# A change to a kernel

A Trainium2 kernel in raw Bass. Each change is traced through the code before it is run; then its result is given, and at the end why.

## The inputs

From the reference program:

~~~python
D_MODEL = 1024
BATCH = 1
SEQ = 256
DEPTH = 1
DEC_BATCH = 1
DEC_SEQ = 1024
PAST_LEN = 512
GRID_W = 64
HEAD_DIM = 64
N_Q_HEADS = 8
N_KV_HEADS = 2
Q_GROUP = N_Q_HEADS // N_KV_HEADS
ATTN_Q_W = N_Q_HEADS * HEAD_DIM
ATTN_KV_W = N_KV_HEADS * HEAD_DIM
Q_BLOCK = 128
ROPE_THETA = 10000.0
DN_HEADS = 8
DN_DK = 64
DN_DV = 64
DN_QK_W = DN_HEADS * DN_DK
DN_V_W = DN_HEADS * DN_DV
DN_CONV = 5
DN_CHUNK = 64
D_FF = -(-8 * D_MODEL // (3 * 256)) * 256
EPS = 1e-6
IN_WIDTHS = (ATTN_Q_W, ATTN_KV_W, ATTN_KV_W, DN_QK_W, DN_QK_W, DN_V_W, DN_V_W,
             2 * DN_HEADS, 2 * DN_HEADS, D_MODEL, D_MODEL)
IN_W = sum(IN_WIDTHS)
kernel_name = 'hybrid_gqa_gdn_prefix_diffusion_step'
_drawn_inputs = setup_inputs
def setup_inputs(seed: int = 0) -> dict:
    key = jax.random.key(seed)
    ks = jax.random.split(key, 32)
    nrm = lambda k, shape, s: jax.random.normal(k, shape, jnp.float32) * s
    dt = jax.random.uniform(ks[13], (DEPTH, 2, DN_HEADS), jnp.float32, 0.001, 0.1)
    return {
        'x_prompt': nrm(ks[0], (BATCH, SEQ, D_MODEL), 1.0),
        'x_sample': nrm(ks[1], (DEC_BATCH, DEC_SEQ, D_MODEL), 1.0),
        'cache_k': nrm(ks[2], (DEC_BATCH, DEPTH, PAST_LEN, N_KV_HEADS, HEAD_DIM), 1.0),
        'cache_v': nrm(ks[3], (DEC_BATCH, DEPTH, PAST_LEN, N_KV_HEADS, HEAD_DIM), 1.0),
        'state_fwd': nrm(ks[4], (DEC_BATCH, DEPTH, DN_HEADS, DN_DK, DN_DV), 0.1),
        'state_bwd': nrm(ks[5], (DEC_BATCH, DEPTH, DN_HEADS, DN_DK, DN_DV), 0.1),
        'c': nrm(ks[6], (DEC_BATCH, D_MODEL), 1.0),
        'c_ctx': nrm(ks[7], (D_MODEL,), 1.0),
        'w_ada': nrm(ks[8], (DEPTH, D_MODEL, 6 * D_MODEL), 0.5 * D_MODEL ** -0.5),
        'b_ada': nrm(ks[9], (DEPTH, 6 * D_MODEL), 0.02),
        'norm1_g': 1.0 + nrm(ks[10], (DEPTH, D_MODEL), 0.1),
        'w_in': nrm(ks[11], (DEPTH, D_MODEL, IN_W), D_MODEL ** -0.5),
        'q_norm_g': 1.0 + nrm(ks[12], (DEPTH, HEAD_DIM), 0.1),
        'k_norm_g': 1.0 + nrm(ks[14], (DEPTH, HEAD_DIM), 0.1),
        'conv_w': nrm(ks[15], (DEPTH, DN_CONV, 2 * DN_QK_W + DN_V_W), DN_CONV ** -0.5),
        'a_log': jnp.log(jax.random.uniform(ks[16], (DEPTH, 2, DN_HEADS), jnp.float32, 1.0, 16.0)),
        'dt_bias': jnp.log(jnp.expm1(dt)),
        'dn_norm_g': 1.0 + nrm(ks[17], (DEPTH, DN_DV), 0.1),
        'w_pa': nrm(ks[18], (DEPTH, ATTN_Q_W, D_MODEL), ATTN_Q_W ** -0.5),
        'w_pb': nrm(ks[19], (DEPTH, DN_V_W, D_MODEL), DN_V_W ** -0.5),
        'w_o': nrm(ks[20], (DEPTH, D_MODEL, D_MODEL), D_MODEL ** -0.5),
        'norm2_g': 1.0 + nrm(ks[21], (DEPTH, D_MODEL), 0.1),
        'w_gate': nrm(ks[22], (DEPTH, D_MODEL, D_FF), D_MODEL ** -0.5),
        'w_up': nrm(ks[23], (DEPTH, D_MODEL, D_FF), D_MODEL ** -0.5),
        'w_down': nrm(ks[24], (DEPTH, D_FF, D_MODEL), D_FF ** -0.5),
    }
def setup_inputs(seed=0):
    import zlib
    import numpy as np
    out = dict(_drawn_inputs(seed))
    spreads = {}
    factors = {'cache_k': 8.0,
     'cache_v': 8.0,
     'state_fwd': 8.0,
     'state_bwd': 28.817,
     'q_norm_g': 8.0,
     'dn_norm_g': 5.401}
    for name, (base, spread) in spreads.items():
        noise = np.random.default_rng([zlib.crc32(name.encode()), seed]).standard_normal(out[name].shape)
        drawn = base * np.exp(spread * noise) if base else spread * noise
        out[name] = jnp.asarray(drawn.astype(out[name].dtype))
    for name, factor in factors.items():
        out[name] = (out[name] * factor).astype(out[name].dtype)
    return out
~~~

## The kernel

This version passes the check below. Parts that the changes do not touch are left out, as marked.

~~~python
from contextlib import ExitStack
import numpy as np
import concourse.bass as bass
from concourse import mybir
F32 = mybir.dt.float32
F32R = mybir.dt.float32r
I32 = mybir.dt.int32
ACT = mybir.ActivationFunctionType
ALU = mybir.AluOpType
AX_X = mybir.AxisListType.X
P = 128
D = 1024
KT = D // P
CTX, LAT = 256, 1024
T = CTX + LAT
NT = T // P
GN = 320
# ... lines 18 to 30 left out
PADDED = T + 8
HT = T // 2
# ... lines 33 to 41 left out
def ada_and_norm(nc, io, keep, h_hi, h_lo):
    with ExitStack() as ctx:
        sb = lambda n, s, d=F32: ctx.enter_context(nc.sbuf_tensor(n, s, d))
        sem = lambda n: ctx.enter_context(nc.semaphore(n))
# ... lines 46 to 61 left out
        x_in = [sem(f"x_in{i}") for i in range(NT)]
# ... lines 63 to 234 left out
def split_product(nc, out, w_hi, w_lo, a_hi, a_lo, ks, first=True, last=True):
    for n, k in enumerate(ks):
        for q, (w, a) in enumerate(((w_hi, a_hi), (w_hi, a_lo), (w_lo, a_hi))):
            ins = nc.tensor.matmul(out, w(k), a(k), start=(first and n == 0 and q == 0), stop=(last and n == len(ks) - 1 and q == 2))
    return ins
def in_projection(nc, io, keep, tab, h_hi, h_lo):
    with ExitStack() as ctx:
        sb = lambda n, s, d=F32: ctx.enter_context(nc.sbuf_tensor(n, s, d))
        sem = lambda n: ctx.enter_context(nc.semaphore(n))
        ROWS, DR0 = NT * NH, CONV_TILES + 1
        raw, whi, wlo = keep["w_raw"], keep["w_hi"], keep["w_lo"]
# ... lines 246 to 263 left out
        ps = [ctx.enter_context(nc.psum_tensor(f"proj_ps{i}", [P, 512], F32)) for i in range(8)]
# ... lines 265 to 271 left out
        w_in = keep["w_in_sems"]
        stored = [sem("stored0"), sem("stored1")]
# ... lines 274 to 280 left out
        rows_done, squared, summed, rooted, inverse, rows_scaled, v_rows, cols_done, cols_out = (
            sem(n) for n in ("rows_done", "squared", "summed", "rooted", "inverse", "rows_scaled", "v_rows", "cols_done", "cols_out"))
# ... lines 283 to 348 left out
        def evacuate(copy, g, t, p, conv, done):
            pieces = segments(g * GN, (g + 1) * GN) if conv else [(g * GN, (g + 1) * GN, 0)]
            src = ps[4 * p + g] if conv else ps[g]
# ... lines 352 to 367 left out
        def _(act):
            cp = lambda o, s: nc.scalar.activation(o, s, ACT.Copy)
            def split_hi(t, p, arrivals, wait=True):
# ... lines 371 to 457 left out
        def _(dve):
# ... lines 459 to 494 left out
            def split_lo(t, p, wait=True):
# ... lines 496 to 499 left out
            def conv(i, first):
                for p in range(2):
# ... lines 502 to 515 left out
                    for c in range(CONV):
                        src = padded[:, p, c:c + PADDED - 4]
# ... lines 518 to 532 left out
            def scaled(j):
# ... lines 534 to 567 left out
        def _(pe):
# ... lines 569 to 624 left out
            def cols(j, n):
# ... lines 626 to 629 left out
                for m in range(4):
                    src = qn(j)[:, m * P:(m + 1) * P] if n == 0 else tile[:, j % 2, m * P:(m + 1) * P]
# ... lines 632 to 658 left out
def delta_scan(nc, io, keep, tab, h_hi, h_lo):
    with ExitStack() as ctx:
        sb = lambda n, s, d=F32: ctx.enter_context(nc.sbuf_tensor(n, s, d))
        sem = lambda n: ctx.enter_context(nc.semaphore("d_" + n))
# ... lines 663 to 669 left out
        XB = sb("x_base", [P, 2, NH, P], F32R)
# ... lines 671 to 674 left out
        XX = sb("x_inv", [P, 2, 2, H4, P], F32R)
# ... lines 676 to 684 left out
        A = [ctx.enter_context(nc.psum_tensor(f"bank_A{e}", [P, 512], F32)) for e in range(2)]
# ... lines 686 to 701 left out
        LV = list(range(4, LEVELS))
# ... lines 703 to 709 left out
        half = lambda h: slice(64 * (h % 2), 64 * (h % 2) + 64)
# ... lines 711 to 755 left out
        def _(sp):
            def load_kq(u):
                src = io["delta_t"][tile(u)][:, 1024:2048].rearrange("p (t n) -> p t n", t=2)
                sp.dma_start(kq[:, u % 4], src).then_inc(kq_in[u % 4], 16)
            def load_kv(u):
                src = io["delta_t"][tile(u)][:, 0:1024].rearrange("p (t n) -> p t n", t=2)
                sp.dma_start(kv[:, u % 2], src).then_inc(kv_in[u % 2], 16)
            def load_rows(u):
                for c in range(2):
                    if has(u - 2):
                        sp.wait_ge(e["a_out"], a_index["k", u - 2, c, 1] + 1)
                    src = io["g_rows"][u % 2, tile(u), 4 * c:4 * c + 4].rearrange("h n -> (h n)").partition_broadcast(P)
# ... lines 768 to 787 left out
            def store(u):
                sp.wait_ge(e["o_ready"], u + 1)
                sp.dma_start(io["o_rows"][u % 2, tile(u)], ost[:, u % 2]).then_inc(o_stored[u % 2], 16)
# ... lines 791 to 870 left out
        def _(pool):
# ... lines 872 to 891 left out
            def body(u):
                if has(u - 1):
                    decayed(u - 1)
                if has(u + 1):
                    k = u + 1
                    for c in range(2):
                        pool.wait_ge(e["a_out"], a_index["k", k, c, 1] + 1)
                        if has(u - 1):
                            pool.wait_ge(e["a_ps"], a_index["y", u - 1, LV[-1], c] + 1)
                        nc.gpsimd.tensor_tensor(NI[:, k % 2, c], NTf[:, k % 4, c], idn(keep["ident"][:]), ALU.add).then_inc(e["ni_ready"], 1)
                if has(u + 3):
                    k = u + 3
                    for c in range(2):
                        pool.wait_ge(e["exp_ready"], 2 * k + c + 1)
                        nc.gpsimd.tensor_tensor(DT[:, k % 2, c], DT[:, k % 2, c], idn(keep["tri"][:, k % 2]), ALU.mult).then_inc(e["di_ready"], 1)
                    for c in range(2):
                        pool.wait_ge(e["di_ready"], 2 * k + c + 1)
                        if has(u - 1):
                            pool.wait_ge(e["a_ps"], a_index["r", u - 1, c] + 1)
                        nc.gpsimd.tensor_tensor(NTf[:, k % 4, c], DT[:, k % 2, c], idn(keep["offdiag"][:]), ALU.mult).then_inc(e["ds_ready"], 1)
                        pool.wait_ge(e["ds_ready"], 2 * k + c + 1)
                        nc.gpsimd.tensor_tensor(NTf[:, k % 4, c], NTf[:, k % 4, c], col(k, NEGB_AT + 4 * c, 4).unsqueeze(2).to_broadcast([P, H4, P]), ALU.mult).then_inc(e["nb_ready"], 1)
# ... lines 914 to 916 left out
        def _(act):
            def split_hi(t):
# ... lines 919 to 946 left out
            def body(u):
                for i, lv in enumerate(LV):
                    fill(u, 3 * i)
                    for c in range(2):
                        if has(u):
                            act.wait_ge(e["z_ps"], z_index[u, lv, c] + 1)
                            nc.scalar.activation(XX[:, c].rearrange("p t h i -> p t (h i)"), BC[c][:], ACT.Copy).then_inc(e["x_ready"], 1)
                        fill(u, 3 * i + 1 + c)
                    if has(u + 1) and lv == LV[1]:
                        inverse_pair(u + 1)
                    if has(u + 3) and lv in (LV[1], LV[2]):
                        decay(u + 3, lv - LV[1])
                for s in range(3 * len(LV), SLOTS):
                    fill(u, s)
# ... lines 961 to 963 left out
        def _(dve):
            def split_lo(t):
# ... lines 966 to 997 left out
            def products(k, c):
                dve.wait_ge(e["nb_ready"], 2 * k + c + 1)
                n, d = NTf[:, k % 4, c], DT[:, k % 2, c]
                for odd in range(2):
                    a = a_index["k", k, c, odd]
                    ps = A[a % 2][:].rearrange("p (h t i) -> p h t i", h=2, t=2)
# ... lines 1004 to 1033 left out
            def body(u):
                for i, lv in enumerate(LV):
                    if has(u):
                        for c in range(2):
                            a = a_index["y", u, lv, c]
                            dve.wait_ge(e["a_ps"], a + 1)
                            nc.vector.tensor_tensor(Y[:, c], bank(a), idn(keep["levels"][:, lv - LV[0], u % 2]), ALU.mult).then_inc(e["a_out"], 1)
                    if has(u - 1):
                        recur(u - 1, REC_AT[lv])
                    if has(u + 1) and i < 2:
                        diagonal(u + 1, BASE_ROWS[2 * i])
                        diagonal(u + 1, BASE_ROWS[2 * i + 1])
                    fill(u, 3 * i)
                    for c in range(2):
                        if has(u + 2) and (lv, c) in K_AT:
                            products(u + 2, K_AT[lv, c])
                        fill(u, 3 * i + 1 + c)
                for c in range(2):
                    if has(u):
                        a = a_index["r", u, c]
                        dve.wait_ge(e["a_ps"], a + 1)
                        nc.vector.tensor_tensor(Y[:, c], bank(a), idn(keep["ident"][:]), ALU.add).then_inc(e["a_out"], 1)
                    if has(u - 1) and c == 0:
                        recur(u - 1, 3)
                    fill(u, 3 * len(LV) + c)
                for c in range(2):
                    if has(u):
                        dve.wait_ge(e["xr_ps"], 2 * u + c + 1)
                        nc.vector.tensor_tensor(WT[:, c], bankB(c), XX[:, c, 1].bitcast(F32), ALU.add).then_inc(e["w_ready"], 1)
                    if has(u - 1) and c == 0:
                        recur(u - 1, 4)
                    fill(u, 3 * len(LV) + 2 + c)
# ... lines 1066 to 1072 left out
        def _(pe):
# ... lines 1074 to 1079 left out
            def fill(u, s):
                for t, g, lo, hi in pieces[u, s]:
# ... lines 1082 to 1088 left out
                    for i in range(lo, hi):
                        k, part = divmod(i, 3)
# ... lines 1091 to 1095 left out
            def recur(u, c):
                if c in (0, 2):
                    operand, done = ((kT, "ks_ps"), None, (qT, "qs_ps"))[c]
# ... lines 1099 to 1135 left out
            def body(u):
                for i, lv in enumerate(LV):
                    src = (lambda x, c, m: XB[:, x, 4 * c + m]) if lv == LV[0] else (lambda x, c, m: XX[:, c, x, m])
# ... lines 1139 to 1197 left out
def gate_and_keys(nc, io, keep, K2, Vs, Qh, Ql):
    with ExitStack() as ctx:
        sb = lambda n, s, d=F32: ctx.enter_context(nc.sbuf_tensor(n, s, d))
        sem = lambda n: ctx.enter_context(nc.semaphore(n))
# ... lines 1202 to 1217 left out
        of = sb("o_fwd", [P, NT, 512])
# ... lines 1219 to 1224 left out
        z_in, z_act, added, squared, summed, small, scaled, o_turned, gated = (
            sem(n) for n in ("z_in", "z_act", "o_added", "o_squared", "o_summed", "o_small", "o_scaled", "o_turned", "o_gated_s"))
        o_in = [sem(f"o_in{j}") for j in range(5)]
# ... lines 1228 to 1329 left out
        def _(act):
            cp = lambda o, s: nc.scalar.activation(o, s, ACT.Copy)
# ... lines 1332 to 1374 left out
        def _(dve):
# ... lines 1376 to 1420 left out
            dve.wait_ge(summed, NT)
# ... lines 1422 to 1425 left out
            for g in range(2):
                for j0 in range(0, KTILES, 4):
# ... lines 1428 to 1430 left out
                    nc.vector.tensor_tensor(low, t_ps[n % 2][64:128, 0:w], low.bitcast(F32), ALU.subtract).then_inc(k_lo, 1)
                    n += 1
            for c in range(2):
                dve.wait_ge(q_hi, c + 1)
                nc.vector.tensor_tensor(flat(Ql[:, 0, 4 * c:4 * c + 4]), q_ps(1 + c), flat(Qh[:, 0, 4 * c:4 * c + 4]).bitcast(F32), ALU.subtract).then_inc(q_lo, 1)
# ... lines 1436 to 1438 left out
def attend(nc, io, keep, w, K2, Vs, Qh, Ql):
    with ExitStack() as ctx:
        sb = lambda n, s, d=F32: ctx.enter_context(nc.sbuf_tensor("t_" + n, s, d))
# ... lines 1442 to 1449 stand in the diff
        for t, _, _ in UNITS:
            base.append(base[-1] + per_unit(t))
        NP_ = base[-1]
        first_of = [base[4 * t] for t in range(len(TILES))]
# ... lines 1454 to 1477 left out
        names = ("gain_in q_in q_rows q_raw q_squared q_mean q_root q_step dup_done q_hi q_lo scores_done block_maxed neg_max "
                 "exp_done t_done hi_ready lo_ready pv_done inv_ready diag_ready wide_ps wide_ready low_ready sum_ready out_ready").split()
        e = {n: sem(n) for n in names}
        stored = [sem(f"stored{n}") for n in range(2)]
        block = ctx.enter_context(nc.Block())
        flat = lambda a: a.rearrange("p h d -> p (h d)")
        QS = [6 if r else 2 for _, _, _, r in TILES]
# ... lines 1485 to 1499 stand in the diff
        def block_of(x):
            u = unit_of[x]
            k = x - base[u]
            return u, k // 3, k % 3
        def freed_by(x):
            u, _, b = block_of(x)
            return base[u] + 2 * b + 2 if TILES[UNITS[u][0]][3] else base[u] + 1
# ... lines 1507 to 1510 left out
        def exps_slice(u, a, j):
            if TILES[UNITS[u][0]][3]:
                x = base[u] + 3 * a + j // 4
                return pf[:, x % SLOTS, (j % 4) * P:(j % 4) * P + P]
            return pf[:, base[u] % SLOTS, a * CTX + j * P:a * CTX + j * P + P]
        @block.sync
        def _(sp):
            sp.dma_start(qg[:], io["q_gain"]).then_inc(e["gain_in"], 16)
            def load(t):
                row, _, _, rotary = TILES[t]
                if t > 1:
                    sp.wait_ge(e["q_rows"], t - 1)
                sp.dma_start(qin[:], io["proj_t"][0:4, :, row * P:(row + 1) * P].rearrange("m p n -> p m n")).then_inc(e["q_in"], 16)
                if rotary:
                    if t > 1:
                        sp.wait_ge(e["q_step"], steps_to(t))
                    sp.dma_start(rt[:], io["rope_tiles"][row - 2:row - 1].rearrange("o p a d -> p (o a) d")).then_inc(e["q_in"], 16)
            def store(t):
# ... lines 1529 to 1553 stand in the diff
            def m_bank(freed, count):
                if m_last:
                    pe.wait_ge(*m_last.pop())
                m_last.append((freed, count))
# ... lines 1558 to 1569 left out
            def scores(x):
                u, a, b = block_of(x)
                t, g, pr = UNITS[u]
                _, key0, _, rotary = TILES[t]
# ... lines 1574 to 1610 left out
            def body(p):
                if p + LEAD < NP_:
                    scores(p + LEAD)
                if 0 <= p < NP_:
                    turn(p)
                if 0 <= p - LAG < NP_:
                    values(p - LAG)
                for u in units_at(p - 1, inv_at):
                    wide(u)
                for t in prep_at(p, 1):
                    rows(t)
                for t in prep_at(p, 14):
                    twice(t, 0)
                for t in prep_at(p, 16):
                    twice(t, 1)
            positions(body)
        @block.scalar
        def _(act):
            cp = lambda o, s: nc.scalar.activation(o, s, ACT.Copy)
# ... lines 1630 to 1643 left out
            def exps(x):
                u, a, b = block_of(x)
                rotary = TILES[UNITS[u][0]][3]
                act.wait_ge(e["neg_max"], sum(2 if TILES[UNITS[v][0]][3] else 1 for v in range(u)) + a + 1)
# ... lines 1648 to 1655 left out
            def exps_hi(p):
# ... lines 1657 to 1659 left out
                cp(ph[:, p % HL], t_ps[p % 2][:]).then_inc(e["hi_ready"], 1)
            def output_low(u):
# ... lines 1662 to 1664 left out
                cp(flat(tmp[:]), o_ps[64:128, 0:256]).then_inc(e["low_ready"], 1)
            def body(p):
                if 0 <= p + EARLY < NP_:
                    exps(p + EARLY)
                if 0 <= p < NP_:
                    exps_hi(p)
                for u in units_at(p, done_at):
                    output_low(u)
                for t in prep_at(p, 1):
                    raw(t)
                for t in prep_at(p, 4):
                    root(t)
                for t in prep_at(p, 14):
# ... lines 1678 to 1686 stand in the diff
            positions(body)
        @block.gpsimd
        def _(pool):
            over_heads = lambda a: a.unsqueeze(1).to_broadcast([P, NH, HD])
# ... lines 1691 to 1696 left out
            def queries(t):
                rotary, n = TILES[t][3], steps_to(t)
                pick = lambda a, at: a.rearrange("p h (x i) -> p h x i", x=2)[:, :, :, at:at + 16]
                sin = lambda part: rt[:, 1].rearrange("p (x i) -> p x i", x=2)[:, :, 16 * part:16 * part + 16].unsqueeze(1).to_broadcast([P, NH, 2, 16])
# ... lines 1701 to 1712 left out
                for part in range(2):
                    nc.gpsimd.tensor_tensor(pick(qt[:], 16 * part), pick(q1[:], 16 - 16 * part), sin(part), ALU.mult).then_inc(e["q_step"], 1)
# ... lines 1715 to 1721 left out
            def output(u):
# ... lines 1723 to 1725 left out
                if t >= 2:
                    pool.wait_ge(stored[t % 2], 16 * (t // 2))
                nc.gpsimd.tensor_tensor(oT[:, t % 2, 2 * g + pr], u_[:, u % 2], invb[:, u % 2], ALU.mult).then_inc(e["out_ready"], 1)
            def body(p):
                for u in units_at(p, inv_at):
                    diagonal(u)
                for u in units_at(p, done_at):
                    output(u)
                for t in prep_at(p, 2):
# ... lines 1735 to 1743 stand in the diff
            positions(body)
        @block.vector
        def _(dve):
            def mean(t):
# ... lines 1748 to 1751 left out
            def queries_lo(t, c):
                dve.wait_ge(e["q_hi"], 2 * t + c - 1)
                nc.vector.tensor_tensor(flat(Ql[:, t % 3, 4 * c:4 * c + 4]), m_ps[:], flat(Qh[:, t % 3, 4 * c:4 * c + 4]).bitcast(F32), ALU.subtract).then_inc(e["q_lo"], 1)
            def maximum(x):
                u, a, b = block_of(x)
                dve.wait_ge(e["scores_done"], x + 1)
                if TILES[UNITS[u][0]][3]:
# ... lines 1759 to 1766 left out
            def exps_lo(p):
# ... lines 1768 to 1770 left out
                nc.vector.tensor_tensor(pl[:, p % HL], t_ps[p % 2][:], ph[:, p % HL].bitcast(F32), ALU.subtract).then_inc(e["lo_ready"], 1)
# ... lines 1772 to 1793 left out
            def body(p):
                if p + LEAD < NP_:
                    maximum(p + LEAD)
                if 0 <= p < NP_:
                    exps_lo(p)
                for u in units_at(p, done_at):
                    output_sum(u)
                for u in units_at(p, inv_at):
                    inverse(u)
                for u in units_at(p - 1, inv_at):
                    widened(u)
                for t in prep_at(p, 3):
                    mean(t)
                for t in prep_at(p, 14):
                    queries_lo(t, 0)
                for t in prep_at(p, 16):
                    queries_lo(t, 1)
            positions(body)
def attention(nc, io, keep, w, weights, merge):
    with ExitStack() as ctx:
# ... lines 1814 to 1820 left out
        w["o_hi"], w["o_lo"] = sb(merge, "o_hi", [P, KT, HT], F32R), sb(merge, "o_lo", [P, KT, HT], F32R)
        w["x1a"] = sb(merge, "x1_first", [P, KT, HT])
        attend(nc, io, keep, w, K2, Vs, Qh, Ql)
HJ = HT // P
def half_segments(half, lo, hi):
    return [(a - half * HT, b - half * HT, s) for a, b, s in segments(half * HT + lo, half * HT + hi)]
def mix_out(nc, io, keep, w, x1, h_hi, h_lo):
    with ExitStack() as ctx:
        tag = "m_"
        sb = lambda n, s, d=F32: ctx.enter_context(nc.sbuf_tensor(tag + n, s, d))
        sem = lambda n: ctx.enter_context(nc.semaphore(tag + n))
        raw, whi, wlo = w["raw"], w["hi"], w["lo"]
        ring = sb("o_and_norm", [P, 4, HT])
        o_hi, o_lo, x1a = w["o_hi"], w["o_lo"], w["x1a"]
        m_hi = sb("merged_hi", [P, KT, HT], F32R)
        m_lo = sb("merged_lo", [P, KT, HT], F32R)
# ... lines 1837 to 1848 stand in the diff
        x1s = (x1a, x1)
        mod, mod_s = keep["mod"], keep["mod_scale"]
        cp = lambda o, s: nc.scalar.activation(o, s, ACT.Copy)
        groups = lambda p, a: ps[p][:, a:a + 2, 0:GN]
        two = lambda a: a.rearrange("p (g n) -> p g n", g=2)
        tok = lambda s: slice(s * HT, (s + 1) * HT)
# ... lines 1855 to 1870 stand in the diff
                    sp.wait_ge(e["m_lo"], n - 1)
                sp.dma_start(gate[:, n % 2, 0], io["proj_t"][10 + t, :, tok(s)]).then_inc(g_in[n % 2], 16)
                sp.dma_start(gate[:, n % 2, 1], io["proj_t"][18 + t, :, tok(s)]).then_inc(g_in[n % 2], 16)
            for n in range(2):
                load_gates(n)
            for u in range(2, NU):
                s, t = u // N, u % N
                sp.wait_ge(e["lo"], u - 1)
                sp.dma_start(raw[:, u % 2], io["w_mix"][t]).then_inc(w_in[u % 2], 16)
                if t < KT and t >= 2:
# ... lines 1881 to 1891 stand in the diff
                    sp.wait_ge(e["x1_ready"], t + 1)
                    sp.dma_start(io["x1_t"][t], x1a[:, t]).then_inc(e["x_out"], 16)
            for p in range(2):
                sp.wait_ge(e["lo"], NU - 1 + p)
                sp.dma_start(raw[:, p], io["w_up"][p]).then_inc(w["up_in"][p], 16)
            sp.wait_ge(e["x_out"], 16 * KT)
        @block.gpsimd
        def _(pool):
            for n in range(2 * KT):
                pool.wait_ge(e["weighted"], 2 * n + 2)
                nc.gpsimd.tensor_tensor(gate[:, n % 2, 0], gate[:, n % 2, 0], gate[:, n % 2, 1], ALU.add).then_inc(e["summed"], 1)
                pool.wait_ge(e["m_hi"], n + 1)
                nc.gpsimd.tensor_tensor(m_lo[:, n % KT], gate[:, n % 2, 0], m_hi[:, n % KT].bitcast(F32), ALU.subtract).then_inc(e["m_lo"], 1)
        @block.scalar
        def _(act):
            def split_hi(u):
                act.wait_ge(w_in[u % 2], 16 * (u // 2 + 1))
                if u >= 2:
# ... lines 1910 to 1918 stand in the diff
                if m >= 2:
                    act.wait_ge(e["sq_summed"], m - 1)
                nc.scalar.activation(sq[:, m % 2], x1a[:, m], ACT.Square).then_inc(e["x1_sq"], 1)
            def root():
                act.wait_ge(e["norm"], 1)
                nc.scalar.activation(rstd[:, 1], rstd[:, 0], ACT.Sqrt).then_inc(e["norm"], 1)
            def shifted(m):
                act.wait_ge(e["scaled"], m + 1)
# ... lines 1927 to 1932 stand in the diff
                    split_hi(u + 1)
                elif u:
                    act.wait_ge(w["up_in"][0], 16)
                    act.wait_ge(e["done"], NU - 1)
                    cp(whi[:, 0], raw[:, 0]).then_inc(w["up_hi"], 1)
                if t < KT:
                    n = s * KT + t
                    act.wait_ge(g_in[n % 2], 32 * (n // 2 + 1))
                    nc.scalar.activation(gate[:, n % 2], gate[:, n % 2], ACT.Sigmoid).then_inc(e["sig"], 1)
                    act.wait_ge(e["summed"], n + 1)
                    cp(m_hi[:, t], gate[:, n % 2, 0]).then_inc(e["m_hi"], 1)
                elif s == 0:
# ... lines 1945 to 1954 left out
        def _(dve):
            def split_lo(u):
                dve.wait_ge(e["hi"], u + 1)
                if u >= 2:
# ... lines 1959 to 1967 stand in the diff
                nc.vector.tensor_scalar(two(rstd[:, 0]), groups(1, 2), 1.0 / D, EPS, ALU.mult, ALU.add).then_inc(e["norm"], 1)
            def inverse():
                dve.wait_ge(e["norm"], 2)
                nc.vector.reciprocal(rstd[:, 0], rstd[:, 1]).then_inc(e["norm"], 1)
                dve.wait_ge(e["norm"], 3)
            def scaled(m):
                if m >= 2:
                    dve.wait_ge(e["h_lo"], m - 1)
                for lo, hi, seg in half_segments(0, 0, HT):
                    last = nc.vector.scalar_tensor_tensor(xs[:, m % 2, lo:hi], x1a[:, m, lo:hi], mod_s[:, 1, m, seg:seg + 1], rstd[:, 0, lo:hi], ALU.mult, ALU.mult)
                last.then_inc(e["scaled"], 1)
            def low(m):
                dve.wait_ge(e["h_hi"], m + 1)
# ... lines 1981 to 1986 stand in the diff
                    split_lo(u + 1)
                elif u:
                    dve.wait_ge(w["up_hi"], 1)
                    dve.wait_ge(e["done"], NU - 1)
                    nc.vector.tensor_tensor(wlo[:, 0], raw[:, 0], whi[:, 0].bitcast(F32), ALU.subtract).then_inc(w["up_lo"], 1)
                if s == 0 and t >= KT:
                    split_o(t)
                if NORM0 + 4 <= u < NORM0 + 4 + KT:
                    scaled(u - NORM0 - 4)
                dve.wait_ge(e["done"], u + 1)
                if t < KT:
                    n = s * KT + t
                    dve.wait_ge(e["sig"], n + 1)
                    for b in range(2):
# ... lines 2001 to 2008 stand in the diff
                    last.then_inc(e["x1_ready"], 1)
                if u == NORM0:
                    mean()
# ... lines 2012 to 2016 left out
        def _(pe):
            part = lambda a, g: lambda k: a[:, k, g * GN:(g + 1) * GN]
            of = lambda a, p: lambda k: a[:, p, k]
            def sum_of_squares(m):
                pe.wait_ge(e["x1_sq"], m + 1)
                for g in range(2):
                    last = nc.tensor.matmul(ps[1][:, 2 + g, 0:GN], keep["ones"][:], sq[:, m % 2, g * GN:(g + 1) * GN], start=(m == 0), stop=(m == KT - 1))
                last.then_inc(e["sq_summed"], 1)
            for u in range(NU):
                s, t, p = u // N, u % N, u % 2
                pe.wait_ge(e["lo"], u + 1)
                if u >= 2:
                    v = u - 2
                    if v % N < KT:
                        pe.wait_ge(e["weighted"], 2 * gated(v) + 2)
# ... lines 2032 to 2049 stand in the diff
                if u == NORM0:
                    sum_of_squares(KT - 2)
                    sum_of_squares(KT - 1)
def feed_forward(nc, io, keep, w, x1, h_hi, h_lo):
    with ExitStack() as ctx:
        sb = lambda n, s, d=F32: ctx.enter_context(nc.sbuf_tensor("f_" + n, s, d))
        sem = lambda n: ctx.enter_context(nc.semaphore("f_" + n))
        raw, whi, wlo = w["raw"], w["hi"], w["lo"]
        f_hi = sb("ff_hi", [P, FT, HT], F32R)
        f_lo = sb("ff_lo", [P, FT, HT], F32R)
        sg = sb("silu_gate", [P, 2, HT])
        hf = sb("ff_f32", [P, 2, HT])
        xs, rstd = sg[:, 0], sg[:, 1]
        ps = [ctx.enter_context(nc.psum_tensor(f"f_ps{p}", [P, 4, 512], F32)) for p in range(2)]
        names = "hi lo done sig prod f_hi f_lo y_t".split()
        E = [{n: w["up_" + n] if half == 0 and n in ("hi", "lo") else sem(f"{n}{half}") for n in names} for half in range(2)]
        W_IN = [w["up_in"], [sem(f"w_in{p}") for p in range(2)]]
        STORED = [[sem(f"stored{half}{p}") for p in range(2)] for half in range(2)]
        x1_in = [sem(f"x1_in{p}") for p in range(2)]
        x1_sq, sq_summed, norm, scaled, h_hi_new, h_lo_new = (sem(n) for n in "x1_sq sq_summed norm scaled h_hi h_lo".split())
# ... lines 2070 to 2074 left out
        cp = lambda o, s: nc.scalar.activation(o, s, ACT.Copy)
# ... lines 2076 to 2089 left out
        def _(sp):
# ... lines 2091 to 2114 left out
            def store(half, m):
                sp.wait_ge(E[half]["y_t"], m + 1)
                sp.dma_start(io["y_t"][m, :, half * HT:(half + 1) * HT], hf[:, m % 2]).then_inc(STORED[half][m % 2], 16)
# ... lines 2118 to 2146 left out
        def _(act):
            def split_hi(half, t, slot, arrivals, nk=KT, wait=True):
# ... lines 2149 to 2197 left out
        def _(dve):
            def split_lo(half, t, slot, nk=KT, wait=True):
# ... lines 2200 to 2204 left out
                nc.vector.tensor_tensor(wlo[:, slot, 0:nk], raw[:, slot, 0:nk], whi[:, slot, 0:nk].bitcast(F32), ALU.subtract).then_inc(E[half]["lo"], 1)
# ... lines 2206 to 2238 left out
            def down(half, m):
# ... lines 2240 to 2254 left out
                for g in range(2):
                    for lo, hi, seg in half_segments(half, g * GN, (g + 1) * GN):
                        src = hf[:, q, lo:hi] if half == 0 else x1[:, m, lo:hi]
# ... lines 2258 to 2264 left out
        def _(pe):
            part = lambda a, g: lambda k: a[:, k, g * GN:(g + 1) * GN]
            of = lambda a, p, k0=0: lambda k: a[:, p, k - k0]
# ... lines 2268 to 2287 left out
            def down(half, m):
# ... lines 2289 to 2291 left out
                for c, (a, b) in enumerate(PARTS):
# ... lines 2293 to 2301 left out
                    ins.then_inc(e["done"], 1)
# ... lines 2303 to 2306 left out
def merge_and_ffn(nc, io, keep, w, merge):
    with ExitStack() as ctx:
# ... lines 2309 to 2311 left out
        x1 = sb("x1_second", [P, KT, HT])
        h_hi, h_lo = sb("h2_hi", [P, KT, HT], F32R), sb("h2_lo", [P, KT, HT], F32R)
        mix_out(nc, io, keep, w, x1, h_hi, h_lo)
        merge.close()
        feed_forward(nc, io, keep, w, x1, h_hi, h_lo)
def build(nc, io):
    with ExitStack() as ctx:
        sb = lambda n, s, d=F32: ctx.enter_context(nc.sbuf_tensor(n, s, d))
        keep = {
            "ident": sb("ident_sb", [P, P]),
            "mod": sb("mod", [P, 48, 2]),
            "mod_scale": sb("mod_scale", [P, 2, KT, 2]),
            "bg": sb("beta_gate_cols", [P, NT, 32]),
            "ones": sb("ones_sb", [P, P]),
        }
# ... lines 2327 to 2333 stand in the diff
            tab = c0.enter_context(nc.sbuf_tensor("scalar_table", [P, 2, NT, SCW], F32))
            h_hi = [c0.enter_context(nc.sbuf_tensor("h_hi0", [P, KT, HT], F32R))]
            h_lo = [c0.enter_context(nc.sbuf_tensor("h_lo0", [P, KT, HT], F32R))]
            keep["w_raw"] = c0.enter_context(nc.sbuf_tensor("w_raw", [P, 2, KT, P], F32))
            keep["w_hi"] = c0.enter_context(nc.sbuf_tensor("w_hi", [P, 2, KT, P], F32R))
            keep["w_lo"] = c0.enter_context(nc.sbuf_tensor("w_lo", [P, 2, KT, P], F32R))
            with ExitStack() as c1:
                h_hi.append(c1.enter_context(nc.sbuf_tensor("h_hi1", [P, KT, HT], F32R)))
                h_lo.append(c1.enter_context(nc.sbuf_tensor("h_lo1", [P, KT, HT], F32R)))
# ... lines 2343 to 2345 left out
                ada_and_norm(nc, io, keep, h_hi, h_lo)
                in_projection(nc, io, keep, tab, h_hi, h_lo)
            with ExitStack() as c2:
# ... lines 2349 to 2351 left out
                delta_scan(nc, io, keep, tab, h_hi[0], h_lo[0])
        with ExitStack() as merge, ExitStack() as weights:
# ... lines 2354 to 2395 left out
        "w_in": tiles_of(w[:, cols]),
# ... lines 2397 to 2417 left out
    io = {n: nc.dram_tensor(f"{n}_dram", a.shape, mybir.dt.from_np(a.dtype), kind="ExternalInput").ap() for n, a in data.items()}
    for n, shape in SCRATCH.items():
        io[n] = nc.dram_tensor(n, shape, F32, kind="Internal").ap()
    for n, shape in RESULTS.items():
        io[n] = nc.dram_tensor(f"{n}_out", shape, F32, kind="ExternalOutput").ap()
# ... lines 2423 to 2428 left out
~~~

## The check

Each version is built for the chip and then run in the instruction-level simulator with its race detector on. The run must end, and the outputs must be finite and agree with the reference within bounds. A version can fail by a data race, a semaphore race, a deadlock, NaN or inf, wrong values, a read of memory that it has not written, or a refusal by the build. The simulator fills memory that was never written with NaN and refuses most reads of bytes that still belong to an earlier tile.

## Change 1, to the kernel above

~~~diff
--- before.py
+++ after.py
@@ -1442,8 +1442,7 @@
         sem = lambda n: ctx.enter_context(nc.semaphore("t_" + n))
         LEAD, EARLY, LAG = 7, 4, 2
         SBANKS, SLOTS, HL, UR = 4, 12, 3, 8
-        LATENT = [(2 + i, CTX, 3, True) for i in range(LAT // P)]
-        TILES = LATENT[:3] + [(i, 0, 1, False) for i in range(CTX // P)] + LATENT[3:]
+        TILES = [(2 + i, CTX, 3, True) for i in range(LAT // P)] + [(i, 0, 1, False) for i in range(CTX // P)]
         UNITS = [(t, g, pr) for t in range(len(TILES)) for g in range(2) for pr in range(2)]
         per_unit = lambda t: 2 * TILES[t][2] if TILES[t][3] else 1
         base = [0]
@@ -1485,15 +1484,16 @@
         steps_to = lambda t: sum(QS[1:t])
         loads_to = lambda t: sum(32 if r else 16 for _, _, _, r in TILES[1:t])
         PREP = {t: first_of[t - 1] - LEAD for t in range(1, len(TILES))}
-        for t in range(3, 6):
-            PREP[t] = PREP[2] + 12 * (t - 2)
+        PREP[len(TILES) - 1] = PREP[len(TILES) - 2] + 10
         prep_at = lambda p, offset: [t for t in range(1, len(TILES)) if PREP[t] + offset == p]
         inv_at = lambda u: base[u] + 2 if per_unit(UNITS[u][0]) > 1 else base[u] - 1
         units_at = lambda p, at: [u for u in range(len(UNITS)) if at(u) == p]
         done_at = lambda u: base[u + 1] - 1 + LAG
-        MERGE_AT = done_at(4 * 4 + 3) + 2
-        o_split_at = lambda p: [k for k in range(KT) if MERGE_AT + 30 + 6 * k == p]
-        w_split_at = lambda p: [k for k in range(2) if MERGE_AT + 84 + 8 * k == p]
+        MERGE_TILE = 5
+        EARLY_K = (4, 5, 6, 7, 0, 1, 2, 3)
+        early = lambda a, n: a[:, EARLY_K[n], (0 if n < 4 else CTX):HT]
+        o_split_at = lambda p: [n for n in range(KT) if first_of[MERGE_TILE] + 10 + 6 * n == p]
+        w_split_at = lambda p: [k for k in range(2) if first_of[MERGE_TILE] + 58 + 8 * k == p]
         def positions(body):
             for p in range(-LEAD, NP_ + LAG + 3):
                 body(p)
@@ -1529,25 +1529,27 @@
                 row = TILES[t][0]
                 sp.wait_ge(e["out_ready"], 4 * t + 4)
                 sp.dma_start(io["oa_t"][:, :, row * P:(row + 1) * P].rearrange("m p n -> p m n"), oT[:, t % 2]).then_inc(stored[t % 2], 16)
-            def body(p):
-                for t in range(1, len(TILES)):
-                    if max(PREP[t] - 4, -LEAD) == p:
-                        load(t)
-                for t in range(len(TILES)):
-                    if done_at(4 * t + 3) == p:
-                        store(t)
-                if p == MERGE_AT:
+            for t in range(1, len(TILES)):
+                load(t)
+                if t >= 2:
+                    store(t - 2)
+                if t == MERGE_TILE:
                     for n in keep["od_out"]:
                         sp.wait_ge(n, 16 * (NT // 5))
                     for n in range(2):
-                        sp.wait_ge(stored[n], 16 * len([t for t in range(5) if t % 2 == n]))
-                    for k in range(KT):
-                        sp.dma_start(w["x1a"][:, k], (io["oa_t"][k] if k < 4 else io["od_t"][k - 4])[:, 0:HT]).then_inc(w["o_in"][k // 4], 16)
+                        sp.wait_ge(stored[n], 16 * len([v for v in range(3) if v % 2 == n]))
+                    for k in range(4):
+                        sp.dma_start(w["x1a"][:, 4 + k], io["od_t"][k][:, 0:HT]).then_inc(w["early_in"], 16)
+                    for k in range(4):
+                        sp.dma_start(w["x1a"][:, k, CTX:HT], io["oa_t"][k][:, CTX:HT]).then_inc(w["early_in"], 16)
                     for k in range(2):
                         sp.dma_start(w["raw"][:, k], io["w_mix"][k]).then_inc(w["w_in"][k], 16)
-            positions(body)
+            store(len(TILES) - 2)
+            store(len(TILES) - 1)
             for n in range(2):
                 sp.wait_ge(stored[n], 16 * (len(TILES) // 2))
+            for k in range(4):
+                sp.dma_start(w["x1a"][:, k, 0:CTX], io["oa_t"][k][:, 0:CTX]).then_inc(w["o_in"], 16)
         @block.tensor
         def _(pe):
             m_last = []
@@ -1678,9 +1680,9 @@
                     queries_hi(t, 0)
                 for t in prep_at(p, 16):
                     queries_hi(t, 1)
-                for k in o_split_at(p):
-                    act.wait_ge(w["o_in"][k // 4], 64)
-                    cp(w["o_hi"][:, k], w["x1a"][:, k]).then_inc(w["o_split"], 1)
+                for n in o_split_at(p):
+                    act.wait_ge(w["early_in"], 128)
+                    cp(early(w["o_hi"], n), early(w["x1a"], n)).then_inc(w["early_hi"], 1)
                 for k in w_split_at(p):
                     act.wait_ge(w["w_in"][k], 16)
                     cp(w["hi"][:, k], w["raw"][:, k]).then_inc(w["split_hi"], 1)
@@ -1735,9 +1737,9 @@
                     squares(t)
                 for t in prep_at(p, 5):
                     queries(t)
-                for k in o_split_at(p):
-                    pool.wait_ge(w["o_split"], k + 1)
-                    nc.gpsimd.tensor_tensor(w["o_lo"][:, k], w["x1a"][:, k], w["o_hi"][:, k].bitcast(F32), ALU.subtract).then_inc(w["o_split_lo"], 1)
+                for n in o_split_at(p):
+                    pool.wait_ge(w["early_hi"], n + 1)
+                    nc.gpsimd.tensor_tensor(early(w["o_lo"], n), early(w["x1a"], n), early(w["o_hi"], n).bitcast(F32), ALU.subtract).then_inc(w["early_lo"], 1)
                 for k in w_split_at(p):
                     pool.wait_ge(w["split_hi"], k + 1)
                     nc.gpsimd.tensor_tensor(w["lo"][:, k], w["raw"][:, k], w["hi"][:, k].bitcast(F32), ALU.subtract).then_inc(w["split_lo"], 1)
@@ -1837,12 +1839,13 @@
         gate = sb("gates", [P, 2, 2, HT])
         sq, rstd, xs = ring[:, 2:4], ring[:, 2:4], ring[:, 0:2]
         ps = [ctx.enter_context(nc.psum_tensor(f"{tag}ps{p}", [P, 4, 512], F32)) for p in range(2)]
+        w_in = w["w_in"]
         g_in = [sem(f"g_in{p}") for p in range(2)]
-        w_in, o_in = w["w_in"], w["o_in"] + [sem(f"o_late{p}") for p in range(2)]
+        o_in = [sem(f"o_late{p}") for p in range(2)]
         x_in = [sem(f"x_in{s}") for s in range(2)]
-        names = "x_out done sig weighted summed m_hi m_lo x1_ready x1_sq sq_summed norm scaled h_hi h_lo".split()
+        names = "x_out o_split o_split_lo done sig weighted summed m_hi m_lo x1_ready x1_sq sq_summed norm scaled h_hi h_lo".split()
         e = {n: sem(n) for n in names}
-        e["hi"], e["lo"], e["o_split"], e["o_split_lo"] = w["split_hi"], w["split_lo"], w["o_split"], w["o_split_lo"]
+        e["hi"], e["lo"] = w["split_hi"], w["split_lo"]
         block = ctx.enter_context(nc.Block())
         N = 2 * KT
         NU = 2 * N
@@ -1855,16 +1858,20 @@
         gated = lambda u: u // N * KT + min(u % N, KT)
         mixed = lambda u: u // N * KT + max(u % N - KT, 0)
         NORM0 = N
-        o_raw = lambda n: x1a[:, n] if n < KT else ring[:, n % 2]
-        o_sem = lambda n: (o_in[n // 4], 64) if n < KT else (o_in[2 + n % 2], 16 * ((n - KT) // 2) + 16)
+        o_raw = lambda n: ring[:, n % 2]
+        splits_to = lambda n: 4 + n - KT
         @block.sync
         def _(sp):
             def load_o(n):
                 s, k = n // KT, n % KT
                 src = io["oa_t"][k] if k < 4 else io["od_t"][k - 4]
                 if n >= KT + 2:
-                    sp.wait_ge(e["o_split_lo"], n - 1)
-                sp.dma_start(o_raw(n), src[:, tok(s)]).then_inc(o_sem(n)[0], 16)
+                    sp.wait_ge(e["o_split_lo"], splits_to(n - 1))
+                sp.dma_start(o_raw(n), src[:, tok(s)]).then_inc(o_in[n % 2], 16)
+            def load_x(half, k):
+                if half == 0:
+                    sp.wait_ge(e["o_split_lo"], 4)
+                sp.dma_start(x1s[half][:, k], io["x_t"][k, :, tok(half)]).then_inc(x_in[half], 16)
             def load_gates(n):
                 s, t = n // KT, n % KT
                 if n >= 2:
@@ -1881,11 +1888,10 @@
                     load_gates(s * KT + t)
                 if s == 0 and KT + 2 <= t < KT + 4:
                     load_gates(t - 2)
-                if s == 0 and t in (4, KT + 4):
-                    half = t // KT
-                    if half == 0:
-                        sp.wait_ge(e["o_split_lo"], KT)
-                    sp.dma_start(x1s[half][:], io["x_t"][:, :, tok(half)].rearrange("m p n -> p m n")).then_inc(x_in[half], 16)
+                if s == 0 and 3 <= t < 3 + KT:
+                    load_x(0, t - 3)
+                if u >= KT + 4 and u < 2 * KT + 4:
+                    load_x(1, u - KT - 4)
                 if s == 0 and t >= KT:
                     load_o(t)
                 if s == 1 and t < KT:
@@ -1910,9 +1916,8 @@
                     act.wait_ge(e["done"], u - 1)
                 cp(whi[:, u % 2], raw[:, u % 2]).then_inc(e["hi"], 1)
             def split_o(n):
-                act.wait_ge(*o_sem(n))
-                if n >= KT:
-                    act.wait_ge(e["done"], KT)
+                act.wait_ge(o_in[n % 2], 16 * ((n - KT) // 2) + 16)
+                act.wait_ge(e["done"], KT)
                 cp(o_hi[:, n % KT], o_raw(n)).then_inc(e["o_split"], 1)
             def squares(m):
                 act.wait_ge(e["x1_ready"], m + 1)
@@ -1927,6 +1932,9 @@
                 for lo, hi, seg in half_segments(0, 0, HT):
                     last = nc.scalar.activation(h_hi[:, m, lo:hi], xs[:, m % 2, lo:hi], ACT.Identity, bias=mod[:, 24 + m, seg:seg + 1])
                 last.then_inc(e["h_hi"], 1)
+            act.wait_ge(w["o_in"], 64)
+            for k in range(4):
+                cp(o_hi[:, k, 0:CTX], x1a[:, k, 0:CTX]).then_inc(e["o_split"], 1)
             for u in range(NU):
                 s, t = u // N, u % N
                 if 2 <= u + 1 < NU:
@@ -1959,9 +1967,8 @@
                     dve.wait_ge(e["done"], u - 1)
                 nc.vector.tensor_tensor(wlo[:, u % 2], raw[:, u % 2], whi[:, u % 2].bitcast(F32), ALU.subtract).then_inc(e["lo"], 1)
             def split_o(n):
-                dve.wait_ge(e["o_split"], n + 1)
-                if n >= KT:
-                    dve.wait_ge(e["done"], KT)
+                dve.wait_ge(e["o_split"], splits_to(n + 1))
+                dve.wait_ge(e["done"], KT)
                 nc.vector.tensor_tensor(o_lo[:, n % KT], o_raw(n), o_hi[:, n % KT].bitcast(F32), ALU.subtract).then_inc(e["o_split_lo"], 1)
             def mean():
                 dve.wait_ge(e["sq_summed"], KT)
@@ -1981,6 +1988,9 @@
                 for lo, hi, seg in half_segments(0, 0, HT):
                     last = nc.vector.scalar_tensor_tensor(h_lo[:, m, lo:hi], xs[:, m % 2, lo:hi], mod[:, 24 + m, seg:seg + 1], h_hi[:, m, lo:hi].bitcast(F32), ALU.add, ALU.subtract)
                 last.then_inc(e["h_lo"], 1)
+            for k in range(4):
+                dve.wait_ge(e["o_split"], k + 1)
+                nc.vector.tensor_tensor(o_lo[:, k, 0:CTX], x1a[:, k, 0:CTX], o_hi[:, k, 0:CTX].bitcast(F32), ALU.subtract).then_inc(e["o_split_lo"], 1)
             for u in range(NU):
                 s, t = u // N, u % N
                 if 2 <= u + 1 < NU:
@@ -2001,8 +2011,7 @@
                         nc.vector.tensor_tensor(two(gate[:, n % 2, b]), groups(u % 2, 2 * b), two(gate[:, n % 2, b]), ALU.mult).then_inc(e["weighted"], 1)
                 else:
                     m = t - KT
-                    if m == 0:
-                        dve.wait_ge(x_in[s], 16)
+                    dve.wait_ge(x_in[s], 16 * (m + 1))
                     for g in range(2):
                         for lo, hi, seg in half_segments(s, g * GN, (g + 1) * GN):
                             last = nc.vector.scalar_tensor_tensor(x1s[s][:, m, lo:hi], ps[u % 2][:, g, lo - g * GN:hi - g * GN], mod[:, 16 + m, seg:seg + 1], x1s[s][:, m, lo:hi], ALU.mult, ALU.add)
@@ -2032,18 +2041,23 @@
                     else:
                         pe.wait_ge(e["x1_ready"], mixed(v) + 1)
                 if t < KT:
-                    for b in range(2):
+                    for b in (range(2) if u else (1, 0)):
                         if u == NORM0 + 1 and b == 1:
                             pe.wait_ge(e["norm"], 1)
-                        if t == 0:
-                            pe.wait_ge(e["o_split_lo"], s * KT + 4 * b + 4)
+                        if u == 0 and b == 1:
+                            pe.wait_ge(w["early_lo"], KT)
+                        elif t == 0:
+                            pe.wait_ge(e["o_split_lo"], s * KT + 4 * b + 4 - 4 * s)
                         for g in range(2):
                             last = split_product(nc, ps[p][:, 2 * b + g, 0:GN], of(whi, p), of(wlo, p), part(o_hi, g), part(o_lo, g), range(4 * b, 4 * b + 4))
                 else:
                     if t == KT:
+                        pe.wait_ge(e["m_lo"], s * KT + KT - 1)
+                        for g in range(2):
+                            split_product(nc, ps[p][:, g, 0:GN], of(whi, p), of(wlo, p), part(m_hi, g), part(m_lo, g), range(KT - 1), last=False)
                         pe.wait_ge(e["m_lo"], s * KT + KT)
                     for g in range(2):
-                        last = split_product(nc, ps[p][:, g, 0:GN], of(whi, p), of(wlo, p), part(m_hi, g), part(m_lo, g), range(KT))
+                        last = split_product(nc, ps[p][:, g, 0:GN], of(whi, p), of(wlo, p), part(m_hi, g), part(m_lo, g), range(KT - 1 if t == KT else 0, KT), first=(t > KT))
                 last.then_inc(e["done"], 1)
                 if s == 0 and t >= KT + 2:
                     sum_of_squares(t - KT - 2)
@@ -2327,7 +2341,7 @@
         keep["w_in_sems"] = [ctx.enter_context(nc.semaphore(f"w_in{p}")) for p in range(2)]
         keep["od_out"] = [ctx.enter_context(nc.semaphore(f"od_out{j}")) for j in range(5)]
         one = lambda n: ctx.enter_context(nc.semaphore("m_" + n))
-        keep["merge"] = {n: one(n) for n in ("split_hi", "split_lo", "o_split", "o_split_lo")} | {n: [one(f"{n}{p}") for p in range(2)] for n in ("w_in", "o_in")}
+        keep["merge"] = {n: one(n) for n in ("split_hi", "split_lo", "early_in", "early_hi", "early_lo", "o_in")} | {"w_in": [one(f"w_in{p}") for p in range(2)]}
         keep["first_sem"] = ctx.enter_context(nc.semaphore("first_sem"))
         with ExitStack() as c0:
             keep["tri"] = c0.enter_context(nc.sbuf_tensor("tri_sb", [P, 2, P], F32))
~~~

### Trace

1. The hunks, in diff order:
 - attend, `TILES`: eight latent tiles first, then two context tiles.
 - `PREP`: only the last tile is special, at +10. `MERGE_TILE = 5`, with `EARLY_K`, `early` and split positions from `first_of[5]`.
 - attend sync: straight loop of `load(t)` and `store(t - 2)`. The merge loads raise `early_in`; four late loads raise `o_in`.
 - attend scalar and gpsimd: eight partial splits into `o_hi`/`o_lo` under `early_hi`/`early_lo`.
 - mix_out: local `o_in`, `o_split`, `o_split_lo`; `splits_to`; `load_x` with one DMA per k on `x_in[half]`.
 - mix_out scalar and vector: prologue splits of columns 0:256, k 0..3; the x wait becomes `16 * (m + 1)`.
 - mix_out tensor: half order (1, 0) at u=0, and a split accumulation at t == KT.
 - build: the semaphore dictionary.

2. Positions. A latent tile spans 24 positions and a context tile 4. So `first_of[5]`=120, `first_of[7]`=168, `first_of[8]`=192, `first_of[9]`=196 and NP_=200. `PREP[8]`=161 and `PREP[9]`=171. Tile 9's last `twice` is at 187, and its first `scores` is at 196-7=189, so it is prepared in time. Tile 8 ends preparation at 177 and is scored from 185. Q slot 9%3=0 was tile 6's, whose last scores were issued at 160.

3. Can tighter preparation deadlock? Pool `queries(9)` is at 176, while PE `twice(8, 1)` is at 177. If the left-out waits hold pool for that duplicate, PE must reach 177 alone. `wide` at 177 serves units with `inv_at` = 176. Pool's body runs `diagonal` before `queries` at 176, so that operand is already made. `twice(8, 1)` otherwise depends on the m bank, which `wide` takes just before it at 177 and DVE's `widened` frees at 177. No cycle appears. The buffer waits inside `queries` are left out.

4. Does sync stall by storing in line? `load(6)` follows `store(3)`, whose output is at `done_at(15)`=96-1+2=97; `rows(6)` is at 120-7+1=114. `load(9)` follows `store(6)`, whose output is at 169; `rows(9)` is at 172. Both loads are issued in time.

5. Merge loads at t=5, issued after `store(3)`. The waits are `stored[0]`>=32 (tiles 0, 2) and `stored[1]`>=16 (tile 1). Can tile 3's increments meet the 16? Pool's `output` for tile 3 waits `stored[1]` >= 16 before filling oT slot 1, and `store(3)` waits for that output. Tile 1 had therefore fully landed. Tiles 0..2 are rows 2, 3, 4, tokens 256:640, exactly `CTX:HT`.

6. Early splits: eight DMAs make 128, and ACT waits 128, the total. Positions are 130, 136 … 172, and the weights are at 178 and 186, inside the range. n=0..3 cover k=4..7 in full; n=4..7 cover k=0..3 from 256. The late four DMAs follow `stored[n]`>=80 (five stores each) and fill 0:256. ACT waits the full 64. Every `o_hi`/`o_lo` byte has a writer.

7. mix PE at u=0: b=1 waits `early_lo`>=8, and b=0 waits `o_split_lo`>=4. Since b=1 runs first, the early columns of k=0..3 are covered as well. `last` is the b=0 product; the Trainium skill's tensor page states that MATMULs complete in program order, so `done` covers b=1. For s=1 the thresholds are 8 and 12: four prologue splits plus n=8..11, then n=12..15.

8. Late splits: DVE for n=8 waits `splits_to(9)`=5; for n=15 it waits 12. `load_o(10)` waits `splits_to(9)`=5, so n=8 has left ring slot 0. `o_in[n % 2]` thresholds are 16, 32, 48, 64, with slot reuse gated by the split, so each parity has one DMA in flight.

9. PE at t == KT: the first part takes k=0..6 with start at k=0 and `last=False`. The second takes k=7 with `first=False`, so its start is false and its stop is true. g=0 and g=1 are different banks, so neither start clears the other. The waits `m_lo`>=7 then 8 cover the operands; `m_lo` 8 needs u=7 only.

10. x1a overwrite: `load_x(0, k)` waits `o_split_lo`>=4, which orders the prologue reads by ACT and DVE. The early pool reads happened in the preceding Block. mix reuses PSUM and SBUF of that Block without per-buffer waits, so the printed structure relies on a join at its end, and PE itself waits `early_lo`.

11. The x loads against their new waits. The writer is `sp.dma_start(x1s[half][:, k], ...).then_inc(x_in[half], 16)`. For half 0, u=3 issues k=0, u=4 issues k=1, through u=10 for k=7. The consumer is `dve.wait_ge(x_in[s], 16 * (m + 1))`: 16 for m=0 at u=8, 32 for m=1, 80 for m=4, 128 for m=7. Is DMA k complete before k+1 is issued? Between two issues sync executes `sp.wait_ge(e["lo"], u - 1)`, which speaks of a weight split, plus weight, gate or `load_o` issues. The `o_split_lo`>=4 wait is met once and stays met. None waits on `x_in`. DVE's first `x_in` wait is at u=8, while sync can already have issued through u=10: `lo`>=9 needs only `split_lo(8)`, done in DVE iteration u=7. All eight half-0 copies may thus have been issued at the wait for 16.

12. Could queue order save it? All eight go through the SP queue. The Trainium skill's DMA page says completion is not FIFO per issuing engine, that the 16 engine increments arrive separately, and that two DMAs in flight on one semaphore let a wait for 16·(k+1) pass before DMA k has landed. For m=0, some increments of k=1..7 could fill the 16, unless another wait already shows that k=0 has landed. The removed form had one DMA per half and one wait for 16, so its increments had a single source. The final threshold of 128 is a total; 16 through 112 are partial counts.

13. Half 1 repeats it: `load_x(1, k)` at u=12..19 on `x_in[1]`, with DVE waits 16..128 from u=24. By then sync has issued all eight. Elsewhere the printed kernel gives successive DMAs a parity semaphore (`o_in[n % 2]`, `w_in[u % 2]`, `stored[t % 2]`) or waits for the total; this wait has neither protection.

14. Weighing: the tile reordering, split counts, PSUM flags and store thresholds close. The suspected fault is the intermediate thresholds on `x_in`, likely an ambiguity of increments, whether or not data arrives late. A stale `x1a` read would be its consequence and might be labelled a data race. The forecast is a semaphore race first; the residual doubt is whether the detector treats copies of one queue as ordered.

Verdict before the run: it fails with a semaphore race (chance of passing: 21 in 100).

### Result

The version passed the check. It also gave the right result on a Trainium2 chip.

## Why change 1 passed

A near version deadlocked:

~~~text
DeadlockException: Deadlock detected!
simulate(): machine quiescent with 53 timeline(s) still parked — deadlock:
  core 0 I-20372: parked on SemWait { wait: SyncWait { sync_type: semaphore, id: 108, ant_name: Some("m_split_lo"), wait_mode: sem_ge_imm, wait_value: Some(2), wait_reg: None }, receive_overhead_ns: 0 }
  core 0 I-20534: parked on SemWait { wait: SyncWait { sync_type: semaphore, id: 157, ant_name: Some("m_weighted"), wait_mode: sem_ge_imm, wait_value: Some(4), wait_reg: None }, receive_overhead_ns: 35 }
[cut]
~~~

From that version to this one:

~~~diff
--- before.py
+++ after.py
@@ -1493,6 +1493,6 @@
         EARLY_K = (4, 5, 6, 7, 0, 1, 2, 3)
         early = lambda a, n: a[:, EARLY_K[n], (0 if n < 4 else CTX):HT]
-        o_split_at = lambda p: [n for n in range(KT) if first_of[MERGE_TILE] + 12 + 8 * n == p]
-        w_split_at = lambda p: [k for k in range(2) if first_of[MERGE_TILE] + 82 + 8 * k == p]
+        o_split_at = lambda p: [n for n in range(KT) if first_of[MERGE_TILE] + 10 + 6 * n == p]
+        w_split_at = lambda p: [k for k in range(2) if first_of[MERGE_TILE] + 58 + 8 * k == p]
         def positions(body):
             for p in range(-LEAD, NP_ + LAG + 3):
~~~

The fragile place is `w_split_at`. Its positions must fall inside `range(-LEAD, NP_ + LAG + 3)`, because `body` is never called for a position outside it, so that work is silently dropped. With eight latent tiles of 24 positions and two context tiles of 4, `first_of[MERGE_TILE]` is 120 and `NP_` is 200, so the last position run is 204.

`first_of[MERGE_TILE] + 58 + 8 * k` gives 178 and 186, so both first weight tiles are split. The near version's `+ 82 + 8 * k` gave 202 and 210. Position 210 never runs, so k=1 raised neither `split_hi` nor `split_lo`. Its activation splits, ending at 120+12+56=188, were in range.

The message fits. `m_split_lo` parked at 2 is likely sync's `sp.wait_ge(e["lo"], u - 1)` at u=3. DVE would stop in `split_lo(2)`, since `hi` is one short of 3. `weighted` then stays at 2, and Pool's `pool.wait_ge(e["weighted"], 2 * n + 2)` at n=1 parks at 4. This rule comes from the code, confirmed by the message.

The new partial splits also hold: `early_lo`>=8 and `o_split_lo`>=4 cover all columns that u=0 reads.

The trace in hindsight. Step 14 went wrong as a forecast. Steps 11 to 13 quote `dve.wait_ge(x_in[s], 16 * (m + 1))` and rightly count that eight copies can have been issued on one semaphore. Step 14 then forecast that the checker reports this as a semaphore race, although it named its doubt about copies of one queue. The run did not. In one queue a write is not ordered after an earlier write, and nothing is ordered across engines. No output shows why no race was reported.

The DMA page says that an intermediate wait on DMAs in flight can pass early, and a passing run does not contradict that. The passing version still has the pattern, and the right result on the chip does not prove an order. The printed code did show slack: `load_x(0, 0)` is issued at u=3 and first needed at u=8; half 1 starts at u=12 and is first needed at u=24. That alone would make a late arrival unlikely; whether other waits already show that the counted copies have landed is not traced here.

Step 6 had the deciding fact, weight splits at 178 and 186 "inside the range", but gave it half a sentence without the bound 204.

To carry over. When a change moves work to computed positions in a bounded schedule, compute the last position against the loop's end, since a skipped split leaves its semaphore short for ever. Intermediate waits on a semaphore shared by in-flight DMAs are a chip hazard by the DMA page, unless other waits already show that the counted DMAs have landed.
